# A change to a kernel

A Trainium2 kernel in Tile. Each change is traced through the code before it is run; then its result is given, and at the end why.

## The inputs

From the reference program:

~~~python
D_MODEL = 1024
BATCH = 1
SEQ = 512
DEPTH = 2
N_MIXERS = 2
N_A_LAYERS = (DEPTH + 1) // 2
N_B_LAYERS = DEPTH // 2
DIL_CONFIGS = ((128, 1), (512, 4), (2048, 16))
N_GROUPS = len(DIL_CONFIGS)
A_HEADS = 8
A_HEAD_DIM = 128
A_WIDTH = A_HEADS * A_HEAD_DIM
A_QKV_COLS = 3 * N_GROUPS * A_WIDTH
B_HEADS = 8
Q_LORA = 256
KV_LORA = 128
NOPE_DIM = 128
ROPE_DIM = 64
V_DIM = 128
QK_DIM = NOPE_DIM + ROPE_DIM
B_IN_COLS = Q_LORA + KV_LORA + ROPE_DIM
D_FF = 4 * D_MODEL
ROPE_THETA = 10000.0
EPS = 1e-6
Q_BLOCK = 128
NEG_FILL = -1e30
DEPTH_2 = 1
D_MIX = D_MODEL
D_ATTN = D_MIX // 2
D_LRU = D_MIX - D_ATTN
HEAD_DIM = 64
V_DIM_2 = 2 * HEAD_DIM
N_ATTN_HEADS = D_ATTN // V_DIM_2
N_LRU_BLOCKS = 8
LRU_BLOCK = D_LRU // N_LRU_BLOCKS
CONV_WIDTH = 4
CONV_PAD = (CONV_WIDTH // 2, CONV_WIDTH - 1 - CONV_WIDTH // 2)
LRU_C = 8.0
MIX_IN = 3 * D_ATTN + 2 * D_LRU
D_FF_2 = ((8 * D_MODEL // 3 + 127) // 128) * 128
N_SUB = 3
_first_inputs = second_inputs
def setup_inputs(seed=0):
    out = dict(first_inputs(seed))
    for name, value in second_inputs(seed + 1).items():
        if name != "x":
            out[name + "_2"] = value
    return out
def setup_inputs(seed=0):
    import zlib
    import numpy as np
    out = dict(_drawn_inputs(seed))
    spreads = {}
    factors = {'norm_mix': 3.663,
     'a_q_gain': 8.0,
     'a_k_gain': 8.0,
     'b_q_a_gain': 8.0,
     'b_kv_a_gain': 4.324,
     'b_q_gain': 8.0,
     'b_k_gain': 8.0,
     'b_ada_2': 4.08,
     'norm_g_2': 4.033,
     'lru_lambda_2': 25.167,
     'conv_w_2': 5.209,
     'conv_b_2': 8.0,
     'lru_w_gate_2': 5.924,
     'lru_b_gate_2': 8.0}
    for name, (base, spread) in spreads.items():
        noise = np.random.default_rng([zlib.crc32(name.encode()), seed]).standard_normal(out[name].shape)
        drawn = base * np.exp(spread * noise) if base else spread * noise
        out[name] = __import__('jax').numpy.asarray(drawn.astype(out[name].dtype))
    for name, factor in factors.items():
        out[name] = (out[name] * factor).astype(out[name].dtype)
    return out
~~~

## The kernel

This version passes the check below. Parts that the changes do not touch are left out, as marked.

~~~python
import math
import numpy as np
import concourse.bass as bass
import concourse.tile as tile
from concourse import mybir
from concourse.masks import make_identity
F32 = mybir.dt.float32
F32R = mybir.dt.float32r
I32 = mybir.dt.int32
AF = mybir.ActivationFunctionType
ALU = mybir.AluOpType
AX = mybir.AxisListType
DRAM = bass.MemoryType.DRAM
PSUM = bass.MemoryType.PSUM
P = 128
S = 512
NB = S // P
D = 1024
KD = D // P
EPS = 1e-6
NEG = -1e30
D_FF = 4096
D_FF2 = 2816
def constants():
    f4 = np.float32
    p = np.arange(P)
    blk = np.arange(NB)
    nat = blk[:, None] * P + p[None, :]
    kv0 = (nat + 64) % S
    g1 = 4 * p[None, :] + blk[:, None]
    def table(order, d):
        freqs = f4(10000.0) ** (-np.arange(0, d, 2, dtype=f4) / f4(d))
        ang = order.astype(f4)[..., None] * freqs.astype(f4)
        c, s = np.cos(ang), np.sin(ang)
        both = np.stack([np.concatenate([c, c], -1), np.concatenate([-s, s], -1)], 0)
        return np.ascontiguousarray(both.transpose(0, 2, 1, 3)).astype(f4)
    rope_a = np.stack([table(o, 128) for o in (nat, kv0, g1)], 0)
    rope_b = table(nat, 64)
    m0 = [np.where(np.abs(nat[b][:, None] - kv0[c % NB][None]) <= 64, 0.0, NEG)
          for b, c in ((0, -1), (0, 0), (1, 0), (1, 1), (3, 2), (3, 3))]
    m1 = np.where(np.abs(p[:, None] - p[None]) <= 64, 0.0, NEG)
    m2 = np.where(p[:, None] % 4 == p[None] % 4, 0.0, NEG)
    masks = np.concatenate(m0 + [m1, m2], 1).astype(f4)
    inv = (10000.0 ** (-np.arange(0, 64, 2, dtype=np.float64) / 64)).astype(f4)
    return {"k_rope_a": rope_a, "k_rope_b": rope_b, "k_masks": masks, "k_inv": inv}
def drain(gen):
    for _ in gen:
        pass
def chain(*gens):
    for g in gens:
        yield from g
class Ahead:
    def __init__(self, thunks):
        self.rest = iter(thunks)
        self.ready = next(self.rest)()
    def __call__(self):
        got, more = self.ready, next(self.rest, None)
        self.ready = more and more()
        return got
def weave(main, *sides):
    for _ in main:
        for s in sides:
            next(s, None)
class Net:
    def __init__(self, ctx, tc, a):
# ... lines 66 to 69 left out
        self.const = ent(tc.tile_pool(name="const", bufs=1))
        self.wp = ent(tc.tile_pool(name="wp", bufs=5))
        self.nrm = ent(tc.tile_pool(name="nrm", bufs=1))
        self.ps = ent(tc.tile_pool(name="ps", bufs=4, space=PSUM))
        self.dram = ent(tc.tile_pool(name="scr", bufs=1, space=DRAM))
        c = self.const
        self.ident = c.tile([P, P], F32, name="ident")
        make_identity(nc, self.ident)
        self.ones = c.tile([P, P], F32R, name="ones")
        nc.gpsimd.tensor_scalar(out=self.ones, in0=self.ident, scalar1=0.0, scalar2=1.0, op0=ALU.mult, op1=ALU.add)
        self.mhalf = c.tile([P, 16], F32, name="mhalf")
        nc.gpsimd.memset(self.mhalf, -0.5)
        self.x = c.tile([P, NB, D], F32, name="x_sb")
        self.hTh = c.tile([P, KD, S + 64], F32R, name="hTh")
        self.hTl = c.tile([P, KD, S + 64], F32R, name="hTl")
        self.lru = None
        self.late = []
    def weight(self, src, eng=None):
        nc = self.nc
        _, m, n = src.shape
        sz = m * n
        raw = self.wp.tile([P, 1024], F32, name="w_raw", tag="w_raw", bufs=3)
        r = raw[:, :sz].rearrange("p (a b) -> p a b", a=m)
        nc.sync.dma_start(out=r, in_=src)
        hi = self.wp.tile([P, 1024], F32R, name="w_hi", tag="w_hi")
        lo = self.wp.tile([P, 1024], F32R, name="w_lo", tag="w_lo")
        nc.scalar.copy(out=hi[:, :sz], in_=raw[:, :sz])
        (eng or nc.vector).tensor_tensor(out=lo[:, :sz], in0=raw[:, :sz], in1=hi[:, :sz].bitcast(F32), op=ALU.subtract)
        v = lambda t: t[:, :sz].rearrange("p (a b) -> p a b", a=m)
        return v(hi), v(lo)
    def cols(self, w, c0, n=256, eng=None):
        kt = w.shape[0] // P
        step = 1024 // n
        r = w.rearrange("(k p) n -> p k n", p=P)
        return [(k, self.weight(r[:, k:min(k + step, kt), c0:c0 + n], eng)) for k in range(0, kt, step)]
    def mm3(self, ps, lh, ll, rh, rl, start, stop):
        mm = self.nc.tensor.matmul
        mm(ps, lh, rl, start=start, stop=False)
        mm(ps, ll, rh, start=False, stop=False)
        mm(ps, lh, rh, start=False, stop=stop)
    def psum(self, tag, bufs):
        return self.ps.tile([P, 512], F32, name="ps_" + tag, tag=tag, bufs=bufs)
    def bank(self):
        return self.psum("mm", 4)
    def tbank(self):
        return self.psum("tr", 2)
    def abank(self):
        return self.psum("at", 2)
    def split(self, hi, lo, src):
        self.nc.scalar.copy(out=hi, in_=src)
        self.nc.vector.tensor_tensor(out=lo, in0=src, in1=hi.bitcast(F32), op=ALU.subtract)
    def linear_T(self, ps, tiles, c, n=P, hT=None, t0=0, tn=S):
        hh, hl = hT or (self.hTh, self.hTl)
        last = tiles[-1][0] + tiles[-1][1][0].shape[1] - 1
        for k0, (wh, wl) in tiles:
            for kk in range(wh.shape[1]):
                k = k0 + kk
                self.mm3(ps, wh[:, kk, c:c + n], wl[:, kk, c:c + n], hh[:, k, t0:t0 + tn], hl[:, k, t0:t0 + tn],
                         k == 0, k == last)
    def linear_N(self, ps, tiles, tok, c, n, hT=None):
        hh, hl = hT or (self.hTh, self.hTl)
        last = tiles[-1][0] + tiles[-1][1][0].shape[1] - 1
        for k0, (wh, wl) in tiles:
            for kk in range(wh.shape[1]):
                k = k0 + kk
                self.mm3(ps, tok(hh, k), tok(hl, k), wh[:, kk, c:c + n], wl[:, kk, c:c + n], k == 0, k == last)
    def halves(self, parts):
        banks = [self.bank() for _ in parts]
        for t0 in (0, S // 2):
            for ps, (wt, c) in zip(banks, parts):
                self.linear_T(ps[:, t0:t0 + S // 2], wt, c, t0=t0, tn=S // 2)
        return banks
    def bcast(self, row, name, bufs=2, pool=None, n=D):
        t = (pool or self.nrm).tile([P, n], F32, name=name, tag=name, bufs=bufs)
        self.nc.sync.dma_start(out=t, in_=row.partition_broadcast(P))
        return t
    def rpow(self, out, ms, eps=EPS):
        n = ms.shape[1]
        self.nc.gpsimd.tensor_scalar(out=ms, in0=ms, scalar1=eps, scalar2=None, op0=ALU.add)
        self.nc.gpsimd.tensor_tensor(out=out, in0=ms, in1=self.mhalf[:, :n], op=ALU.pow)
    def squares(self, ms, hf, src):
        self.nc.scalar.activation(out=self.junk(), in_=src, func=AF.Square, scale=1.0 / 32.0, accum_out=ms[:, hf:hf + 1])
    def row_rstd(self, ms):
        rs = self.nrm.tile([P, 1], F32, name="rs", tag="rs", bufs=4)
        self.nc.gpsimd.tensor_scalar(out=rs, in0=ms[:, 0:1], scalar1=ms[:, 1:2], scalar2=EPS, op0=ALU.add, op1=ALU.add)
        self.nc.gpsimd.tensor_tensor(out=rs, in0=rs, in1=self.mhalf[:, 0:1], op=ALU.pow)
        return rs
    def pair(self):
        return self.nrm.tile([P, 2], F32, name="ms", tag="ms", bufs=3 * NB)
    def norm_to_hT(self, gain, shift=None):
        nc = self.nc
        mss = [self.pair() for _ in range(NB)]
        def half(b, hf):
# ... lines 163 to 167 left out
            h = self.nrm.tile([P, D], F32, name="h_nrm", tag="h_nrm", bufs=2)
# ... lines 169 to 178 left out
    def flush(self, keep=0):
        while len(self.late) > keep:
            self.late.pop(0)()
    def to_T(self, h, b, j):
        nc = self.nc
        t = self.abank() if j else self.tbank()
        for q in range(4):
            nc.tensor.transpose(t[:, q * P:(q + 1) * P], h[:, (4 * j + q) * P:(4 * j + q + 1) * P], self.ident)
        v = t.rearrange("p (k t) -> p k t", k=4)
        ks, ts = slice(4 * j, 4 * j + 4), slice(b * P, (b + 1) * P)
        self.split(self.hTh[:, ks, ts], self.hTl[:, ks, ts], v)
    def ffn_relu(self, pool, w1, w2, fill):
        nc = self.nc
        nch = D_FF // 512
        def up(c):
            ah = pool.tile([P, 4, 512], F32R, name="ah", tag="ah")
            al = pool.tile([P, 4, 512], F32R, name="al", tag="al")
# ... lines 196 to 199 left out
            for j, wt in enumerate(wts):
                for m in range(2):
# ... lines 202 to 206 left out
                    r = pool.tile([P, 512], F32, name="r", tag="r", bufs=2)
                    a2 = pool.tile([P, 512], F32, name="a2", tag="a2", bufs=2)
# ... lines 209 to 212 left out
        def down(c, hid):
            wt = self.rows(w2, c * 4, 4)
            for _ in self.accumulate(hid, wt, self.add_x):
                next(fill, None)
        def last(hids):
            for _ in self.finish(w2, hids, lambda ps, b, hf: self.add_x(ps, b, hf, True)):
                next(fill, None)
        self.chunked(nch, up, down, last)
    def rows(self, w, k0, n):
        r = w.rearrange("(k p) n -> p k n", p=P)
        return [(k, self.weight(r[:, k0 + k:k0 + k + 1, :])) for k in range(n)]
    def accumulate(self, hid, wt, sink):
        ah, al = hid
        tok = lambda b: (lambda t, k: t[:, k, b * P:(b + 1) * P])
        for b in range(NB):
            for hf in range(2):
                ps = self.bank()
                self.linear_N(ps, wt, tok(b), hf * 512, 512, (ah, al))
                sink(ps, b, hf)
                yield
    def add_x(self, ps, b, hf, last=False):
        xs = self.x[:, b, hf * 512:(hf + 1) * 512]
        self.nc.vector.tensor_tensor(out=xs, in0=ps, in1=xs, op=ALU.add)
        if last:
            self.done(b, hf)
    def chunked(self, nch, up, down, last):
        prev = up(0)
        for c in range(1, nch):
            hid = up(c)
            if c < nch - 1:
                down(c - 1, prev)
                prev = hid
        last((prev, hid))
    def finish(self, w, hids, sink):
        r = w.rearrange("(k p) n -> p k n", p=P)
        n = 4 * len(hids)
        k0 = w.shape[0] // P - n
        for hf in range(2):
            cs = slice(hf * 512, (hf + 1) * 512)
            wt = [self.weight(r[:, k0 + k:k0 + k + 2, cs]) for k in range(0, n, 2)]
            for b in range(NB):
                ps = self.bank()
                bs = slice(b * P, (b + 1) * P)
                for k in range(n):
                    (ah, al), (wh, wl) = hids[k // 4], wt[k // 2]
                    self.mm3(ps, ah[:, k % 4, bs], al[:, k % 4, bs], wh[:, k % 2, :], wl[:, k % 2, :],
                             k == 0, k == n - 1)
                sink(ps, b, hf)
                yield
    def mixer_a(self, pool):
        nc, a = self.nc, self.a
        tabs = self.dram.tile([3, 2, 2, P, NB, P], F32, name="tab_a")
        masks = pool.tile([P, 1024], F32, name="masks", tag="masks", bufs=1)
        mask0 = [masks[:, 0:512], None, masks[:, 256:768]]
        mask12 = [None, masks[:, 768:896], masks[:, 896:1024]]
        w = a["a_w_qkv"][0]
        wo = a["a_w_o"][0].rearrange("(k p) n -> p k n", p=P)
        nat = lambda t, k, b: t[:, k, b * P:(b + 1) * P]
        shifted = lambda t, k, b: t[:, k, 64 + b * P:64 + (b + 1) * P]
        strided = lambda t, k, b: t[:, k, b:S:4]
        toks = [(nat, shifted, shifted), (strided,) * 3, (strided,) * 3]
        st_dram = self.dram.tile([4, 2, 4, S], F32, name="st_a")
        f_dram = self.dram.tile([4, 4, NB, P], F32, name="f_a")
        def table(qd, g, wh, cs, gb):
            t = pool.tile([P, NB, P], F32, name="tab", tag="tab", bufs=6)
            if qd:
                nc.sync.dma_start(out=t, in_=tabs[g, wh, cs])
                return t
            nc.sync.dma_start(out=t, in_=a["k_rope_a"][(wh, 2, 2)[g], cs])
            nc.gpsimd.tensor_tensor(out=t, in0=t, in1=gb[:, cs:cs + 1, :].to_broadcast([P, NB, P]), op=ALU.mult)
            nc.gpsimd.dma_start(out=tabs[g, wh, cs], in_=t)
            return t
        def tables(qd, g):
            tab = {}
            for wh in range(2):
                gb = None
                if qd == 0:
                    gain = a["a_q_gain" if wh == 0 else "a_k_gain"][0, g]
                    gb = pool.tile([P, 2, P], F32, name="gb", tag="pr", bufs=4)
                    nc.sync.dma_start(out=gb[:, 0, :], in_=gain.partition_broadcast(P))
                    nc.sync.dma_start(out=gb[:, 1, 0:64], in_=gain[64:128].partition_broadcast(P))
                    nc.sync.dma_start(out=gb[:, 1, 64:128], in_=gain[0:64].partition_broadcast(P))
                for cs in range(2):
                    tab[wh, cs] = table(qd, g, wh, cs, gb)
            return tab
        def rotate(u, wh, bp, ps, tab):
            heads = ps.rearrange("p (n d) -> p n d", d=P)
            ss = pool.tile([P, 4], F32, name="ss", tag="ss", bufs=4)
            t1 = pool.tile([P, 512], F32, name="t1", tag="t1", bufs=4)
            t2 = pool.tile([P, 512], F32, name="t2", tag="t2", bufs=1)
            sc = 1.0 if wh == 0 else 1.0 / math.sqrt(128.0)
            for n in range(4):
                nc.scalar.activation(out=t2[:, n * P:(n + 1) * P], in_=heads[:, n, :], func=AF.Square, scale=sc,
                                     accum_out=ss[:, n:n + 1])
            if wh == 0:
                self.rpow(u["rq"][:, 4 * bp:4 * bp + 4], ss, EPS * P)
                y = ps
            else:
                rk = pool.tile([P, 4], F32, name="rk", tag="rk", bufs=2)
                self.rpow(rk, ss)
                y = pool.tile([P, 512], F32, name="yk", tag="yk", bufs=1)
                for n in range(4):
                    nc.scalar.activation(out=y[:, n * P:(n + 1) * P], in_=heads[:, n, :], func=AF.Copy,
                                         scale=rk[:, n:n + 1])
            cb = tab[wh, 0][:, 2 * bp:2 * bp + 2, :].unsqueeze(2).to_broadcast([P, 2, 2, P])
            sb = tab[wh, 1][:, 2 * bp:2 * bp + 2, :].rearrange("p b (e i) -> p b e i", e=2)
            sb = sb.unsqueeze(2).to_broadcast([P, 2, 2, 2, 64])
            v4 = lambda t: t.rearrange("p (b h d) -> p b h d", b=2, h=2)
            v5 = lambda t: t.rearrange("p (b h e i) -> p b h e i", b=2, h=2, e=2)
            nc.vector.tensor_tensor(out=v4(t1), in0=v4(y), in1=cb, op=ALU.mult)
            nc.vector.tensor_tensor(out=v5(t2), in0=v5(y)[:, :, :, ::-1, :], in1=sb, op=ALU.mult)
            nc.vector.tensor_tensor(out=t1, in0=t1, in1=t2, op=ALU.add)
            return t1
        def turn(u, dst, pre):
            for h in range(2):
                t = self.tbank()
                for b in range(NB):
                    n = (b % 2) * 2 + h
                    nc.tensor.transpose(t[:, b * P:(b + 1) * P], pre[b // 2][:, n * P:(n + 1) * P], self.ident)
                o = pool.tile([P, S], F32, name=dst, tag=dst, bufs=3)
                nc.scalar.copy(out=o, in_=t)
                u[dst][h] = o
        def project(qd, g, u):
            wt = self.cols(w, g * D + qd * 256, eng=nc.gpsimd if (qd, g) == (0, 1) else None)
            tab = tables(qd, g)
            u["rq"] = pool.tile([P, 8], F32, name="rq", tag="rq", bufs=3)
            pre = {}
            for wh in range(3):
                if wh:
                    wt = self.cols(w, (wh * 3 + g) * D + qd * 256)
                if wh == 2:
                    u["v"] = pool.tile([P, NB, 256], F32, name="v", tag="v", bufs=2)
                for bp in range(2):
                    ps = self.bank()
                    for i in range(2):
                        b = 2 * bp + i
                        self.linear_N(ps[:, i * 256:(i + 1) * 256], wt, lambda t, k: toks[g][wh](t, k, b), 0, 256)
                        if i == 0:
                            yield
                    if wh == 2:
                        nc.scalar.copy(out=u["v"][:, 2 * bp:2 * bp + 2, :], in_=ps.rearrange("p (b n) -> p b n", b=2))
                    else:
                        pre[wh, bp] = rotate(u, wh, bp, ps, tab)
                    if wh == 1 and bp == 1:
                        turn(u, "qT", (pre[0, 0], pre[0, 1]))
                    yield
            u["kpre"] = (pre[1, 0], pre[1, 1])
        def softmax(u, g, h, s0, st):
            kpb = 1 if g else 2
            bpb = 4 // kpb
            nb, den = st[:, 0, h], st[:, 1, h]
            v = lambda t: t.rearrange("p (b k) -> p b k", b=bpb)
            qT, kT, rq = u["qT"][h], u["kT"][h], u["rq"].rearrange("p (b h) -> p h b", h=2)[:, h]
            sc = self.abank()
            for i in range(bpb):
                b = s0 + i
                lhs = qT[:, b * P:(b + 1) * P]
                if g or b:
                    k0 = (b if g else b - 1) * P
                    nc.tensor.matmul(sc[:, i * kpb * P:(i + 1) * kpb * P], lhs, kT[:, k0:k0 + kpb * P],
                                     start=True, stop=True)
                else:
                    nc.tensor.matmul(sc[:, 0:P], lhs, kT[:, 384:512], start=True, stop=True)
                    nc.tensor.matmul(sc[:, P:256], lhs, kT[:, 0:P], start=True, stop=True)
            pr = pool.tile([P, 512], F32, name="pr", tag="pr", bufs=4)
            mx = pool.tile([P, NB], F32, name="mx", tag="mx", bufs=4)
            mk = mask12[g].unsqueeze(1).to_broadcast([P, NB, P]) if g else v(mask0[s0])
            nc.vector.tensor_tensor(out=v(pr), in0=v(sc), in1=mk, op=ALU.add)
            bs = slice(s0, s0 + bpb)
            nc.vector.tensor_reduce(out=mx[:, bs], in_=v(pr), axis=AX.X, op=ALU.max, negate=True)
            nc.vector.tensor_tensor(out=nb[:, bs], in0=mx[:, bs], in1=rq[:, bs], op=ALU.mult)
            for i in range(bpb):
                b = s0 + i
                nc.scalar.activation(out=v(pr)[:, i, :], in_=v(pr)[:, i, :], func=AF.Exp, bias=nb[:, b:b + 1],
                                     scale=rq[:, b:b + 1], accum_out=den[:, b:b + 1])
            return pr
        def flip(pr):
            t = self.tbank()
            for n in range(4):
                nc.tensor.transpose(t[:, n * P:(n + 1) * P], pr[:, n * P:(n + 1) * P], self.ident)
            pt = pool.tile([P, 512], F32, name="pt", tag="pt", bufs=2)
            nc.scalar.copy(out=pt, in_=t)
            return pt
        def values(u, g, h, pts):
            kpb = 1 if g else 2
            pv = self.abank()
            for b in range(NB):
                for i in range(kpb):
                    n = b * kpb + i
                    nc.tensor.matmul(pv[:, b * P:(b + 1) * P],
                                     u["v"][:, (b if g else (b - 1 + i) % NB), h * P:(h + 1) * P],
                                     pts[n // 4][:, (n % 4) * P:(n % 4 + 1) * P], start=i == 0, stop=i == kpb - 1)
            return pv
        def attend_strided(qd, g, u, og):
            turn(u, "kT", u["kpre"])
            yield
            st = pool.tile([P, 2, 2, NB], F32, name="st", tag="st", bufs=3)
            prs = []
            for h in range(2):
                prs.append(softmax(u, g, h, 0, st))
                yield
            nc.sync.dma_start(out=st_dram[qd, g - 1].rearrange("n (p b) -> p n b", b=NB),
                              in_=st.rearrange("p s h b -> p (s h) b"))
            pts = []
            for h in range(2):
                pts.append(flip(prs[h]))
                yield
                yield
            for h in range(2):
                pv = values(u, g, h, [pts[h]])
                o = pool.tile([P, S], F32, name="og", tag="og", bufs=4)
                nc.scalar.copy(out=o.rearrange("p (m r) -> p r m", r=4), in_=pv.rearrange("p (r m) -> p r m", r=4))
                og[g, h] = o
                yield
                yield
        def attend_local(qd, u, og):
            turn(u, "kT", u["kpre"])
            s = pool.tile([P, 2, 2, 8], F32, name="cs", tag="cs", bufs=1)
            nc.sync.dma_start(out=s.rearrange("p g s n -> p (g s n)"),
                              in_=st_dram[qd].rearrange("g n (b p) -> p (g n b)", p=P))
            yield
            st = pool.tile([P, 2, 2, NB], F32, name="st", tag="st", bufs=3)
            prs = []
            for h in range(2):
                for s0 in (0, 2):
                    prs.append(softmax(u, 0, h, s0, st))
                    yield
            own = st.rearrange("p s h b -> p s (h b)")
            T = lambda n, name: pool.tile([P, n, 8], F32, name=name, tag=name, bufs=1)
            lo, e, dn = T(1, "clo"), T(3, "ce"), T(3, "cd")
            tt = nc.vector.tensor_tensor
            tt(out=lo[:, 0], in0=s[:, 0, 0], in1=s[:, 1, 0], op=ALU.min)
            tt(out=lo[:, 0], in0=lo[:, 0], in1=own[:, 0], op=ALU.min)
            tt(out=e[:, 0:2], in0=lo.to_broadcast([P, 2, 8]), in1=s[:, :, 0], op=ALU.subtract)
            tt(out=e[:, 2], in0=lo[:, 0], in1=own[:, 0], op=ALU.subtract)
            nc.scalar.activation(out=e, in_=e, func=AF.Exp)
            tt(out=dn[:, 0:2], in0=e[:, 0:2], in1=s[:, :, 1], op=ALU.mult)
            tt(out=dn[:, 2], in0=e[:, 2], in1=own[:, 1], op=ALU.mult)
            tt(out=lo[:, 0], in0=dn[:, 0], in1=dn[:, 1], op=ALU.add)
            tt(out=lo[:, 0], in0=lo[:, 0], in1=dn[:, 2], op=ALU.add)
            nc.vector.reciprocal(out=lo, in_=lo)
            tt(out=e, in0=e, in1=lo.to_broadcast([P, 3, 8]), op=ALU.mult)
            t = self.tbank()
            nc.tensor.transpose(t[0:16, 0:P], e[:, 0:2].rearrange("p g n -> p (g n)"), self.ident)
            row = pool.tile([16, P], F32, name="crow", tag="crow", bufs=1)
            nc.scalar.copy(out=row, in_=t[0:16, 0:P])
            nc.sync.dma_start(out=f_dram[qd].rearrange("n b p -> (n b) p"), in_=row)
            fs = {}
            for h in range(2):
                for g in (1, 2):
                    f = pool.tile([P, S], F32, name="f", tag="f", bufs=3)
                    nc.sync.dma_start(out=f, in_=f_dram[qd, (g - 1) * 2 + h].rearrange("b p -> (b p)").partition_broadcast(P))
                    fs[g, h] = f
            yield
            for h in range(2):
                pts = []
                for n in range(2):
                    pr = prs[2 * h + n]
                    for i in range(2):
                        b = 2 * n + i
                        nc.vector.tensor_scalar(out=pr[:, i * 256:(i + 1) * 256], in0=pr[:, i * 256:(i + 1) * 256],
                                                scalar1=e[:, 2, h * NB + b:h * NB + b + 1], scalar2=None, op0=ALU.mult)
                    pts.append(flip(pr))
                    yield
                pv = values(u, 0, h, pts)
                for g in (1, 2):
                    tt(out=og[g, h], in0=og[g, h], in1=fs[g, h], op=ALU.mult)
                    tt(out=og[g, h], in0=og[1, h] if g == 2 else pv, in1=og[g, h], op=ALU.add)
                oh = pool.tile([P, S], F32R, name="oh", tag="oh", bufs=2)
                ol = pool.tile([P, S], F32R, name="ol", tag="ol", bufs=2)
                self.split(oh, ol, og[2, h])
                u["o", h] = (oh, ol)
                yield
        side, post = iter(()), iter(())
        for qd in range(4):
            og = {}
            for g in (1, 2, 0):
                u = {"qT": [None, None], "kT": [None, None]}
                for _ in project(qd, g, u):
                    next(post, None)
                    next(side, None)
                if g == 1 and qd == 0:
                    nc.sync.dma_start(out=masks, in_=a["k_masks"])
                    for t in (self.hTh, self.hTl):
                        nc.scalar.copy(out=t[:, :, S:S + 64], in_=t[:, :, 0:64].bitcast(F32))
                drain(side)
                drain(post)
                if g:
                    side = attend_strided(qd, g, u, og)
                else:
                    side = attend_local(qd, u, og)
                if g == 1 and qd in (1, 2):
                    post = self.out_pair(wo, qd - 1, last)
                if g == 0 and qd == 3:
                    post = self.out_pair(wo, 2, last)
                if g == 0:
                    last = u
# ... lines 510 to 514 left out
        drain(side)
        drain(self.out_pair(wo, 3, last))
    def out_pair(self, wo, pr, u):
        wt = [self.weight(wo[:, 2 * pr + i:2 * pr + i + 1, :]) for i in range(2)]
        nat = lambda h, e, b: u["o", h][e][:, b * P:(b + 1) * P]
        for b in range(NB):
            for hf in range(2):
                ps = self.bank()
                for h, (wh, wl) in enumerate(wt):
                    c = slice(hf * 512, (hf + 1) * 512)
                    self.mm3(ps, nat(h, 0, b), nat(h, 1, b), wh[:, 0, c], wl[:, 0, c], h == 0, h == 1)
                self.add_x(ps, b, hf, pr == 3)
                yield
    def mixer_b(self, pool):
        nc, a = self.nc, self.a
        T = lambda shape, name, bufs, dt=F32: pool.tile(shape, dt, name=name, tag=name, bufs=bufs)
        nat = lambda t, k, b: t[:, k, b * P:(b + 1) * P]
        blk = lambda b: (lambda t, k: nat(t, k, b))
        gqa = self.bcast(a["b_q_a_gain"][0], "gqa", 1, pool, 256)
        gkva = self.bcast(a["b_kv_a_gain"][0], "gkva", 1, pool, 128)
        tab, gn = {}, {}
        for n, name in (("q", "b_q_gain"), ("k", "b_k_gain")):
            gain = a[name][0]
# ... lines 538 to 552 left out
        wt = self.cols(a["b_w_in"][0], 0, 448)
# ... lines 554 to 577 left out
        wo = a["b_w_o"][0].rearrange("(k p) n -> p k n", p=P)
        def prep(pr, u):
            wkt = [(2, self.weight(wkv[:, pr * 512:(pr + 1) * 512].unsqueeze(1)))]
            qn, kn = (self.nrm.tile([P, D], F32, name="h_nrm", tag="h_nrm", bufs=2).rearrange(
# ... lines 582 to 586 left out
            def turned(n, h):
                src, srcr = {"q": (qn, qr), "k": (kn, krh)}[n]
                t = self.tbank()
                for b in range(NB):
                    s = src[:, b, h, :] if h < 2 else srcr[:, b].rearrange("p h d -> p (h d)")
                    nc.tensor.transpose(t[:, b * P:(b + 1) * P], s, self.ident)
                hi, lo = T([P, S], f"{n}Th", 4, F32R), T([P, S], f"{n}Tl", 4, F32R)
                self.split(hi, lo, t)
                u[n, h] = (hi, lo)
# ... lines 596 to 639 left out
        def scores(u, h, b):
# ... lines 641 to 654 left out
            return pr
        def turn(h, b, pr):
            t = self.tbank()
            for c in range(4):
                nc.tensor.transpose(t[:, c * P:(c + 1) * P], pr[:, c * P:(c + 1) * P], self.ident)
            ks, bs = slice(0, 4), slice(b * P, (b + 1) * P)
            self.split(self.hTh[:, ks, bs], self.hTl[:, ks, bs], t.rearrange("p (c t) -> p c t", c=4))
        def values(u, h):
            ps = self.bank()
            for c in range(4):
                self.mm3(ps, u["vh"][:, c, h, :], u["vl"][:, c, h, :], self.hTh[:, c, 0:S],
                         self.hTl[:, c, 0:S], c == 0, c == 3)
            o = T([P, S], "boh", 3, F32R), T([P, S], "bol", 3, F32R)
            self.split(o[0], o[1], ps)
            u["o", h] = o
# ... lines 670 to 676 left out
        kg, kt = T([P, NB, 64], "kg", 1), T([P, NB, 64], "sqj", 1)
# ... lines 678 to 680 left out
        for _ in range(9):
# ... lines 682 to 684 left out
        for slot in range(4 * 8 + 4):
# ... lines 686 to 704 left out
    def ada_steps(self, pool, part):
        nc, a = self.nc, self.a
        if part == 0:
            self.ada = self.dram.tile([9, D], F32, name="ada")
            self.cond = self.const.tile([P, KD], F32, name="cond")
# ... lines 710 to 713 left out
        T = lambda n, name, bufs, dt=F32: pool.tile([n, 512], dt, name=name, tag=name, bufs=bufs)
        for n in range(9 * part, 9 * part + 9):
# ... lines 716 to 724 left out
            for k0 in range(0, KD, 2):
                raw = pool.tile([P, 2, 512], F32, name="ada_w", tag="ada_w", bufs=2)
# ... lines 727 to 764 left out
        def half(b, hf, y):
            c = slice(hf * 512, (hf + 1) * 512)
            self.squares(mss[b], hf, y[:, c])
            (nc.vector if hf else nc.gpsimd).tensor_tensor(out=y[:, c], in0=y[:, c], in1=gate[:, c], op=ALU.mult)
            if hf == 0:
                return
            rs = self.row_rstd(mss[b])
            for n in range(2):
                c = slice(n * 512, (n + 1) * 512)
                xs = self.x[:, b, c]
                nc.vector.scalar_tensor_tensor(out=xs, in0=y[:, c], scalar=rs, in1=xs, op0=ALU.mult, op1=ALU.add)
                self.done(b, n)
        return half
    def swiglu(self, pool, j, w_in, w_out):
        nc = self.nc
        gate = self.bcast(self.ada[3 * j + 2], "gate", 1, pool)
        y = pool.tile([P, NB, D], F32, name="y", tag="y", bufs=1)
        add = self.residual(gate)
        chunks = [(0, 2)] + [(c, 4) for c in range(2, D_FF2 // P, 4)]
        def up(c):
            k0, n = chunks[c]
            ah = pool.tile([P, 4, 512], F32R, name="gh", tag="gh")
            al = pool.tile([P, 4, 512], F32R, name="gl", tag="gl")
            for i in range(n // 2):
# ... lines 789 to 792 left out
                for m in range(2):
# ... lines 794 to 799 left out
                    r = pool.tile([P, 512], F32, name="sg", tag="sg", bufs=2)
# ... lines 801 to 803 left out
            return ah, al
        def sink(c, last=False):
            def go(ps, b, hf):
                ys = y[:, b, hf * 512:(hf + 1) * 512]
                if c:
                    nc.vector.tensor_tensor(out=ys, in0=ps, in1=ys, op=ALU.add)
                else:
                    nc.scalar.copy(out=ys, in_=ps)
                if last:
                    add(b, hf, y[:, b, :])
            return go
        def down(c, hid):
            k0, n = chunks[c]
            drain(self.accumulate(hid, self.rows(w_out, k0, n), sink(c)))
        self.chunked(len(chunks), up, down, lambda hids: drain(self.finish(w_out, hids, sink(1, True))))
    def lru_constants(self, pool):
        nc, a = self.nc, self.a
        K = lambda shape, name: self.const.tile(shape, F32, name=name)
        T = lambda shape, name: pool.tile(shape, F32, name=name, tag=name, bufs=1)
        gb, cw, cb = K([P, 4, 4], "gbias"), K([P, 4, 4], "cw"), K([P, 4], "cb")
# ... lines 824 to 848 left out
    def recurrence(self, pool, ahead, rec):
        nc, a = self.nc, self.a
        v, act, pl = nc.vector, nc.scalar.activation, nc.gpsimd
        gb, cw, cb, pos, ngt = self.lru
        T = lambda n, bufs, cols=S: pool.tile([P, cols], F32, name=n, tag=n, bufs=bufs)
        wv = a["lru_w_gate_2"][0].rearrange("d g (c e) i j -> e i (d g) c j", e=2)
        xcs, gws = {}, {}
        def project_x(c2):
            gw = pool.tile([P, 4, 2, P], F32, name="gw", tag="gw", bufs=1)
# ... lines 858 to 919 left out
        def project_y(c2):
            wy = ahead()
            for m in range(2):
                c = 2 * c2 + m
                py = self.bank()
                self.linear_T(py, wy, m * P)
                gy = T("xp", 1, S + 3)[:, 0:S]
                act(out=gy, in_=py, func=AF.Gelu_apprx_tanh)
                v.tensor_tensor(out=rec[:, c, :], in0=rec[:, c, :], in1=gy, op=ALU.mult)
                yield
        return project_x, scans, project_y
    def rope_c(self, pool):
        nc, a = self.nc, self.a
        v = nc.vector
        T = lambda shape, name, dt=F32: pool.tile(shape, dt, name=name, tag=name, bufs=1)
# ... lines 935 to 944 left out
        c1 = 6.28125
# ... lines 946 to 951 left out
        cos, sin = (self.const.tile([P, NB, 64], F32, name=n) for n in ("cosc", "sinc"))
# ... lines 953 to 964 left out
        lam = self.const.tile([P, 1], F32, name="lamd")
# ... lines 966 to 968 left out
        sg = self.const.tile([P, P], F32, name="sgc")
# ... lines 970 to 972 left out
    def mixer_c(self, pool):
        nc, a, tc = self.nc, self.a, self.tc
        v = nc.vector
        T = lambda shape, name, bufs, dt=F32: pool.tile(shape, dt, name=name, tag=name, bufs=bufs)
# ... lines 977 to 980 left out
        nat = lambda t, k, b: t[:, k, b * P:(b + 1) * P]
        qkv = [[wh * 512 + hp * 256 for wh in range(3)] for hp in range(2)]
        ahead = Ahead([lambda c0=c0: self.cols(w, c0)
                       for c0 in qkv[0][:1] + [1536] + qkv[0][1:] + [1792] + qkv[1] + [2048, 2304]])
        def project(hp, u):
            u["v"] = T([P, NB, 256], "cv", 2)
            for wh in range(3):
                wt = ahead()
                pre = []
                for bp in range(2):
                    ps = self.bank()
                    for i in range(2):
                        b = 2 * bp + i
                        self.linear_N(ps[:, i * 256:(i + 1) * 256], wt, lambda t, k: nat(t, k, b), 0, 256)
                    if wh == 2:
                        nc.scalar.copy(out=u["v"][:, 2 * bp:2 * bp + 2, :], in_=ps.rearrange("p (b n) -> p b n", b=2))
                        yield
                        continue
                    t1, t2 = T([P, 512], "ct1", 2), T([P, 512], "ct2", 1)
                    v4 = lambda t: t.rearrange("p (b m d) -> p b m d", b=2, m=4)
                    v5 = lambda t: t.rearrange("p (b m e i) -> p b m e i", b=2, m=4, e=2)
                    bs = slice(2 * bp, 2 * bp + 2)
                    cb = cos[:, bs, :].unsqueeze(2).to_broadcast([P, 2, 4, 64])
                    sb = sin[:, bs, :].rearrange("p b (e i) -> p b e i", e=2).unsqueeze(2)
                    v.tensor_tensor(out=v4(t1), in0=v4(ps), in1=cb, op=ALU.mult)
                    v.tensor_tensor(out=v5(t2), in0=v5(ps)[:, :, :, ::-1, :], in1=sb.to_broadcast([P, 2, 4, 2, 32]),
                                    op=ALU.mult)
                    v.tensor_tensor(out=t1, in0=t1, in1=t2, op=ALU.add)
                    pre.append(t1)
                    yield
                if wh < 2:
                    for h in range(2):
                        t = self.tbank()
                        for b in range(NB):
                            n = (b % 2) * 256 + h * P
                            nc.tensor.transpose(t[:, b * P:(b + 1) * P], pre[b // 2][:, n:n + P], self.ident)
                        n = "qk"[wh]
                        hi, lo = T([P, S], f"c{n}h", 3, F32R), T([P, S], f"c{n}l", 3, F32R)
                        self.split(hi, lo, t)
                        u[n, h] = (hi, lo)
                    yield
        def scores(ap, u, h, b):
# ... lines 1023 to 1029 left out
            mx = ap.tile([P, 2], F32, name="cmx", tag="cmx", bufs=4)
            den = ap.tile([P, 2], F32, name="cden", tag="cden", bufs=4)
            pr = [ap.tile([P, S], F32, name="cp", tag="cp", bufs=3) for m in range(2)]
# ... lines 1033 to 1043 left out
        def values(ap, u, h, b, pr, po):
            t = self.tbank()
            for c in range(4):
                nc.tensor.transpose(t[:, c * P:(c + 1) * P], pr[:, c * P:(c + 1) * P], self.ident)
            wt = ap.tile([P, S], F32, name="cwt", tag="cwt", bufs=1)
            nc.scalar.copy(out=wt, in_=t)
            for c in range(4):
                nc.tensor.matmul(po[:, b * P:(b + 1) * P], wt[:, c * P:(c + 1) * P], u["v"][:, c, h * P:(h + 1) * P],
                                 start=c == 0, stop=c == 3)
        def finish(ap, hd, po):
            ss = ap.tile([P, 4], F32, name="css", tag="css", bufs=2)
# ... lines 1055 to 1059 left out
            rs = ap.tile([P, 4], F32, name="crs", tag="crs", bufs=2)
# ... lines 1061 to 1097 left out
        with tc.tile_pool(name="catt", bufs=1, reuse_waits="tile") as ap:
            with tc.tile_pool(name="lru", bufs=1, reuse_waits="tile") as lp:
# ... lines 1100 to 1114 left out
            with tc.tile_pool(name="cout", bufs=1, reuse_waits="tile") as op:
                y = op.tile([P, NB, D], F32, name="cy")
# ... lines 1117 to 1120 left out
                for k in range(2):
                    self.split(self.hTh[:, k, 0:S], self.hTl[:, k, 0:S], att[:, k, :])
                def out(k0):
                    wt = self.rows(wm, k0, 4)
                    for b in range(NB):
# ... lines 1126 to 1139 left out
def body(ctx, tc, a, out, stages=None):
# ... lines 1141 to 1144 left out
    for n, st in enumerate(stages):
        after = (stages + (None,))[n + 1]
        with tc.tile_pool(name="st" + st, bufs=2, reuse_waits="tile") as pool:
            tag, bufs = {"A": ("t2", 1), "B": ("bpr", 3), "F": ("r", 2), "G": ("sg", 2), "C": ("ct2", 1)}[st[0]]
            net.junk = lambda: pool.tile([P, 512], F32, name=tag, tag=tag, bufs=bufs)
# ... lines 1150 to 1174 left out
            if net.lru is None:
                with tc.tile_pool(name="ctab", bufs=1, reuse_waits="tile") as tp:
# ... lines 1177 to 1184 left out
def kernel(**inputs):
    from contextlib import ExitStack
    import concourse.bacc as bacc
    from concourse.bass_utils import run_bass_kernel_spmd
    nc = bacc.Bacc("TRN2", target_bir_lowering=False, num_devices=1)
    arrays = {k: np.ascontiguousarray(v) for k, v in inputs.items()}
    arrays.update(constants())
    aps = {k: nc.dram_tensor(k, v.shape, mybir.dt.from_np(v.dtype), kind="ExternalInput").ap()
           for k, v in arrays.items()}
    out = nc.dram_tensor("out_0_dram", (1, S, D), F32, kind="ExternalOutput").ap()
# ... lines 1195 to 1200 left out
~~~

## The check

Each version is built for the chip and then run in the instruction-level simulator with its race detector on. The run must end, and the outputs must be finite and agree with the reference within bounds. A version can fail by a data race, a semaphore race, a deadlock, NaN or inf, wrong values, a read of memory that it has not written, or a refusal by the build. The simulator fills memory that was never written with NaN and refuses most reads of bytes that still belong to an earlier tile. Tile gives a tile its slot at its first write; tiles of one tag take their slots in the order in which the code first writes them, while other ready work may be reordered; a deadlock over slots is found when the kernel is built.

## Change 1, to the kernel above

~~~diff
--- before.py
+++ after.py
@@ -84,13 +84,15 @@
         self.hTl = c.tile([P, KD, S + 64], F32R, name="hTl")
         self.lru = None
         self.late = []
-    def weight(self, src, eng=None):
+    def weight(self, *srcs, eng=None):
         nc = self.nc
-        _, m, n = src.shape
+        _, m, n = srcs[0].shape
+        n *= len(srcs)
         sz = m * n
         raw = self.wp.tile([P, 1024], F32, name="w_raw", tag="w_raw", bufs=3)
-        r = raw[:, :sz].rearrange("p (a b) -> p a b", a=m)
-        nc.sync.dma_start(out=r, in_=src)
+        r = raw[:, :sz].rearrange("p (a c b) -> p a c b", a=m, c=len(srcs))
+        for c, src in enumerate(srcs):
+            nc.sync.dma_start(out=r[:, :, c, :], in_=src)
         hi = self.wp.tile([P, 1024], F32R, name="w_hi", tag="w_hi")
         lo = self.wp.tile([P, 1024], F32R, name="w_lo", tag="w_lo")
         nc.scalar.copy(out=hi[:, :sz], in_=raw[:, :sz])
@@ -101,7 +103,7 @@
         kt = w.shape[0] // P
         step = 1024 // n
         r = w.rearrange("(k p) n -> p k n", p=P)
-        return [(k, self.weight(r[:, k:min(k + step, kt), c0:c0 + n], eng)) for k in range(0, kt, step)]
+        return [(k, self.weight(r[:, k:min(k + step, kt), c0:c0 + n], eng=eng)) for k in range(0, kt, step)]
     def mm3(self, ps, lh, ll, rh, rl, start, stop):
         mm = self.nc.tensor.matmul
         mm(ps, lh, rl, start=start, stop=False)
@@ -270,7 +272,7 @@
         nat = lambda t, k, b: t[:, k, b * P:(b + 1) * P]
         shifted = lambda t, k, b: t[:, k, 64 + b * P:64 + (b + 1) * P]
         strided = lambda t, k, b: t[:, k, b:S:4]
-        toks = [(nat, shifted, shifted), (strided,) * 3, (strided,) * 3]
+        toks = nat, shifted, shifted
         st_dram = self.dram.tile([4, 2, 4, S], F32, name="st_a")
         f_dram = self.dram.tile([4, 4, NB, P], F32, name="f_a")
         def table(qd, g, wh, cs, gb):
@@ -323,40 +325,104 @@
             nc.vector.tensor_tensor(out=v5(t2), in0=v5(y)[:, :, :, ::-1, :], in1=sb, op=ALU.mult)
             nc.vector.tensor_tensor(out=t1, in0=t1, in1=t2, op=ALU.add)
             return t1
-        def turn(u, dst, pre):
+        def rotate_pair(u, b, ps, tab):
+            heads = ps.rearrange("p (n d) -> p n d", d=P)
+            ss = pool.tile([P, 4], F32, name="ss", tag="ss", bufs=4)
+            t1 = pool.tile([P, 512], F32, name="t1", tag="t1", bufs=4)
+            t2 = pool.tile([P, 512], F32, name="t2", tag="t2", bufs=1)
+            for n in range(4):
+                nc.scalar.activation(out=t2[:, n * P:(n + 1) * P], in_=heads[:, n, :], func=AF.Square,
+                                     scale=1.0 if n < 2 else 1.0 / math.sqrt(128.0), accum_out=ss[:, n:n + 1])
+            rk = pool.tile([P, 4], F32, name="rk", tag="rk", bufs=2)
+            self.rpow(u["rq"][:, 2 * b:2 * b + 2], ss[:, 0:2], EPS * P)
+            self.rpow(rk[:, 0:2], ss[:, 2:4])
+            yk = pool.tile([P, 512], F32, name="yk", tag="yk", bufs=1)
+            for n in range(2):
+                nc.scalar.activation(out=yk[:, n * P:(n + 1) * P], in_=heads[:, 2 + n, :], func=AF.Copy,
+                                     scale=rk[:, n:n + 1])
+            v3 = lambda t: t.rearrange("p (h d) -> p h d", h=2)
+            v4 = lambda t: t.rearrange("p (h e i) -> p h e i", h=2, e=2)
+            for wh, y in enumerate((ps[:, 0:256], yk[:, 0:256])):
+                c = slice(wh * 256, wh * 256 + 256)
+                cb = tab[wh, 0][:, b:b + 1, :].to_broadcast([P, 2, P])
+                sb = tab[wh, 1][:, b, :].rearrange("p (e i) -> p e i", e=2).unsqueeze(1).to_broadcast([P, 2, 2, 64])
+                nc.vector.tensor_tensor(out=v3(t1[:, c]), in0=v3(y), in1=cb, op=ALU.mult)
+                nc.vector.tensor_tensor(out=v4(t2[:, c]), in0=v4(y)[:, :, ::-1, :], in1=sb, op=ALU.mult)
+            nc.vector.tensor_tensor(out=t1, in0=t1, in1=t2, op=ALU.add)
+            return t1
+        def turn(u, dst, pick):
             for h in range(2):
                 t = self.tbank()
                 for b in range(NB):
-                    n = (b % 2) * 2 + h
-                    nc.tensor.transpose(t[:, b * P:(b + 1) * P], pre[b // 2][:, n * P:(n + 1) * P], self.ident)
+                    nc.tensor.transpose(t[:, b * P:(b + 1) * P], pick(b, h), self.ident)
                 o = pool.tile([P, S], F32, name=dst, tag=dst, bufs=3)
                 nc.scalar.copy(out=o, in_=t)
                 u[dst][h] = o
-        def project(qd, g, u):
-            wt = self.cols(w, g * D + qd * 256, eng=nc.gpsimd if (qd, g) == (0, 1) else None)
+        wr = w.rearrange("(k p) n -> p k n", p=P)
+        def wide(c0, c1, eng=None):
+            return [(k, self.weight(wr[:, k:k + 2, c0:c0 + 256], wr[:, k:k + 2, c1:c1 + 256], eng=eng))
+                    for k in range(0, KD, 2)]
+        def both(wt, bp):
+            banks = [self.bank(), self.bank()]
+            for k0, (wh, wl) in wt:
+                for i, ps in enumerate(banks):
+                    for kk in range(2):
+                        k, b = k0 + kk, 2 * bp + i
+                        self.mm3(ps, strided(self.hTh, k, b), strided(self.hTl, k, b), wh[:, kk, :], wl[:, kk, :],
+                                 k == 0, k == KD - 1)
+                if k0 < KD - 2:
+                    yield
+            yield banks
+        def project_strided(qd, g, u, vs):
+            c0 = g * D + qd * 256
+            wt = wide(c0, 3 * D + c0, nc.gpsimd if (qd, g) == (0, 1) else None)
             tab = tables(qd, g)
             u["rq"] = pool.tile([P, 8], F32, name="rq", tag="rq", bufs=3)
+            pre = []
+            for bp in range(2):
+                for banks in both(wt, bp):
+                    if banks:
+                        pre += [rotate_pair(u, 2 * bp + i, ps, tab) for i, ps in enumerate(banks)]
+                    yield
+            u["pre"] = lambda wh: lambda b, h: pre[b][:, (2 * wh + h) * P:(2 * wh + h + 1) * P]
+            if g == 1:
+                wt = wide(7 * D + qd * 256, 8 * D + qd * 256)
+                v12 = pool.tile([P, NB, 512], F32, name="v12", tag="v12", bufs=1)
+                for bp in range(2):
+                    for banks in both(wt, bp):
+                        for i, ps in enumerate(banks or ()):
+                            nc.scalar.copy(out=v12[:, 2 * bp + i, :], in_=ps)
+                        yield
+                vs[1], vs[2] = v12[:, :, 0:256], v12[:, :, 256:512]
+            u["v"] = vs[g]
+        def project(qd, u):
+            wt = self.cols(w, qd * 256)
+            tab = tables(qd, 0)
+            u["rq"] = pool.tile([P, 8], F32, name="rq", tag="rq", bufs=3)
             pre = {}
+            pick = lambda wh: lambda b, h: pre[wh, b // 2][:, ((b % 2) * 2 + h) * P:((b % 2) * 2 + h + 1) * P]
             for wh in range(3):
                 if wh:
-                    wt = self.cols(w, (wh * 3 + g) * D + qd * 256)
+                    wt = self.cols(w, wh * 3 * D + qd * 256)
                 if wh == 2:
-                    u["v"] = pool.tile([P, NB, 256], F32, name="v", tag="v", bufs=2)
+                    u["v"] = pool.tile([P, NB, 256], F32, name="v", tag="v", bufs=1)
                 for bp in range(2):
                     ps = self.bank()
                     for i in range(2):
                         b = 2 * bp + i
-                        self.linear_N(ps[:, i * 256:(i + 1) * 256], wt, lambda t, k: toks[g][wh](t, k, b), 0, 256)
+                        self.linear_N(ps[:, i * 256:(i + 1) * 256], wt, lambda t, k: toks[wh](t, k, b), 0, 256)
                         if i == 0:
                             yield
+                    if wh == bp == 0:
+                        yield
                     if wh == 2:
                         nc.scalar.copy(out=u["v"][:, 2 * bp:2 * bp + 2, :], in_=ps.rearrange("p (b n) -> p b n", b=2))
                     else:
                         pre[wh, bp] = rotate(u, wh, bp, ps, tab)
                     if wh == 1 and bp == 1:
-                        turn(u, "qT", (pre[0, 0], pre[0, 1]))
+                        turn(u, "qT", pick(0))
                     yield
-            u["kpre"] = (pre[1, 0], pre[1, 1])
+            u["pre"] = pick
         def softmax(u, g, h, s0, st):
             kpb = 1 if g else 2
             bpb = 4 // kpb
@@ -404,8 +470,9 @@
                                      pts[n // 4][:, (n % 4) * P:(n % 4 + 1) * P], start=i == 0, stop=i == kpb - 1)
             return pv
         def attend_strided(qd, g, u, og):
-            turn(u, "kT", u["kpre"])
-            yield
+            for wh, n in enumerate("qk"):
+                turn(u, n + "T", u["pre"](wh))
+                yield
             st = pool.tile([P, 2, 2, NB], F32, name="st", tag="st", bufs=3)
             prs = []
             for h in range(2):
@@ -417,16 +484,14 @@
             for h in range(2):
                 pts.append(flip(prs[h]))
                 yield
-                yield
             for h in range(2):
                 pv = values(u, g, h, [pts[h]])
                 o = pool.tile([P, S], F32, name="og", tag="og", bufs=4)
                 nc.scalar.copy(out=o.rearrange("p (m r) -> p r m", r=4), in_=pv.rearrange("p (r m) -> p r m", r=4))
                 og[g, h] = o
                 yield
-                yield
         def attend_local(qd, u, og):
-            turn(u, "kT", u["kpre"])
+            turn(u, "kT", u["pre"](1))
             s = pool.tile([P, 2, 2, 8], F32, name="cs", tag="cs", bufs=1)
             nc.sync.dma_start(out=s.rearrange("p g s n -> p (g s n)"),
                               in_=st_dram[qd].rearrange("g n (b p) -> p (g n b)", p=P))
@@ -485,10 +550,10 @@
                 yield
         side, post = iter(()), iter(())
         for qd in range(4):
-            og = {}
+            og, vs = {}, {}
             for g in (1, 2, 0):
                 u = {"qT": [None, None], "kT": [None, None]}
-                for _ in project(qd, g, u):
+                for _ in project_strided(qd, g, u, vs) if g else project(qd, u):
                     next(post, None)
                     next(side, None)
                 if g == 1 and qd == 0:
@@ -1186,7 +1251,7 @@
     from contextlib import ExitStack
     import concourse.bacc as bacc
     from concourse.bass_utils import run_bass_kernel_spmd
-    nc = bacc.Bacc("TRN2", target_bir_lowering=False, num_devices=1)
+    nc = bacc.Bacc("TRN2", target_bir_lowering=False, num_devices=1, dynamic_dma_scratch_size=8192)
     arrays = {k: np.ascontiguousarray(v) for k, v in inputs.items()}
     arrays.update(constants())
     aps = {k: nc.dram_tensor(k, v.shape, mybir.dt.from_np(v.dtype), kind="ExternalInput").ap()
~~~

### Trace

1. The hunks in order.
- `weight(*srcs, eng=None)`: several DMAs fill one `w_raw`; tags `w_raw` (3), `w_hi`, `w_lo` (5 each, from `wp` `bufs=5`).
- `cols`: passes `eng` by keyword.
- `toks`: now a single triple for group 0.
- `rotate_pair`, `turn(u, dst, pick)`: tags `ss`, `t1`, `t2`, `rk`, `yk`; tags `qT`, `kT`, PSUM tag `tr`.
- `wide`, `both`, `project_strided`: four weight tiles, two `mm` banks at a time, new tag `v12` (1 slot).
- `project`: group 0 only; `v` goes from 2 slots to 1; one extra `yield`.
- `attend_strided`: turns q and k, and loses two `yield`s.
- Driver: `vs` dictionary, choice of projection.
- `kernel`: `dynamic_dma_scratch_size=8192`.

2. `weight`. With one source, c=1 and the view is the old one with a unit axis. With two sources from `wide`, each source is [128, 2, 256], so m=2, n=512 and sz=1024. The source DMAs write columns 0:256 and 256:512 of each k, together all 1024 words. Does any caller still pass `eng` by position, where it would become a source? The printed callers `rows`, `finish`, `out_pair` and `prep` pass only a source, and `cols` uses the keyword. No unwritten byte results.

3. Columns of `wide`. q starts at `g*D + qd*256` and k at `3*D + c0`, matching the old `(wh*3+g)*D + qd*256` for wh=0 and 1. The value columns 7D and 8D are wh=2 with g=1 and g=2. `vs[1]`, `vs[2]` split `v12` accordingly. The indices agree.

4. `rotate_pair`. Heads 0 and 1 are q, heads 2 and 3 are k, for one block b. The four Squares fill all of `t2` and `ss`. `rq` columns 2b and 2b+1 match the reader's `"p (b h) -> p h b"`. `yk` columns 0:256 are written before they are read. Each vector product has one PSUM or SBUF data input and an SBUF table. GpSimd in `rpow` sees only SBUF tiles, which is what the Trainium skill's PSUM page requires of it. Both 256-column halves of `t1` and `t2` are written before the final add. It closes.

5. `t1` has 4 slots, and `pre` in a strided projection holds all four until both turns. Does the next projection ask for `t1` first? In `project_strided` the first `rotate_pair` follows three yields, and the side generator turns q at the first and k at the second. In `project` the first `rotate` follows `if i == 0: yield` and `if wh == bp == 0: yield`, again two side steps. The added yield closes this one.

6. `v12` and `v`. `v12` is written in g=1 after the first four yields. Its last reader is the g=2 attention, which runs beside the g=0 projection and is drained by `drain(side)` before the next quarter. `v` is written in g=0 and read by `attend_local` beside the next g=1 projection, which does not allocate `v`. One slot each suffices.

7. Space: `v12` adds 8192 bytes per partition and one fewer `v` returns 4096. The net growth of 4096 is small, and the scratch argument asks for a smaller carveout. No refusal follows from the printed lines.

8. PSUM `mm` and weight slots with the `post` generator. `if g == 1 and qd in (1, 2): post = self.out_pair(wo, qd - 1, last)` is reached after the g=1 projection, so at qd=1 `post` is stepped inside the g=2 `project_strided` loop. Lines 510 to 514 are left out; the driver as printed consumes `post` there through `next(post, None)`.

9. Weight slots at qd=1, g=2. Before the first yield, `wide` makes W0, W1, W2, W3, four of the five `w_hi`/`w_lo` slots. `both(wt, 0)` writes banks A0 and A1 with W0 and yields. The first `next(post)` runs `wt = [self.weight(...) for i in range(2)]`: O1 takes the fifth slot and O2 is a sixth tile. Which tile must go first? W0 to W3 are each read again in `both(wt, 1)`, since `for bp in range(2)` reuses the same `wt`. O1 is needed by every step of `out_pair`. The earliest possible release is therefore W0, after its matmuls at bp=1. Is that reachable without O2?

10. `mm` bank order. `both` at bp=0 yields after k0=0, 2 and 4, and a fourth time by `yield banks`. Each is passed on by `project_strided`, and the driver calls `next(post, None)` at each. Every post step takes one `self.bank()`. So the code's first-write order on tag `mm` is A0, A1, P1, P2, P3, P4, B0, B1, with four slots.
- A0, A1, P1, P2 fill the four slots.
- A0 and A1 need only W0 to W3, all available; the rotations release them, and P3 and P4 take their slots.
- B0 then needs one of P1 to P4 to finish.

11. Can any P finish? Each runs `for h, (wh, wl) in enumerate(wt)` with mm3 over h=0 (O1) and h=1 (O2), and only then `add_x` reads and releases the bank. All four need O2. O2 needs the release of W0, which needs the bp=1 matmuls into B0 and B1, and B0 needs a P bank. The cycle is O2 → W0 → B0 → P1..P4 → O2.

12. Could reordering escape? Other ready work may run ahead, such as A0 and A1 with W1 to W3, and that is already allowed for. B0 cannot be first written before P3 and P4, because tiles of one tag are first written in code order. If P1's h=0 matmul blocks earlier, progress only shrinks. Does the side generator use `mm`? `flip` and `turn` use `tbank`; `softmax` and `values` use `abank`; so it neither adds nor frees a bank here.

13. Why the earlier count differs: `cols` with n=256 has `step = 4`, giving two tiles per projection third; with O1 and O2 that is four of five, and the next third reuses the previous third's released tiles. `wide` doubles the live set to four and spans two bank rounds, giving six.

14. Remaining places. At qd=0, g=1 `post` is empty, and four W tiles followed by four value tiles drain in order, since the second set is made after both bp rounds. `attend_strided` with fewer yields stays in order, and its DMA of `st` into `st_dram` still precedes `attend_local`'s read, a dependency Tile tracks.

15. Weighing. The data paths, columns and new tags hold. The slot cycle of step 11 rests on printed counts (five weight slots, four `mm` banks, four post steps before B0) and is independent of timing, so it should appear when the slots are assigned at build, before any value is computed. The forecast is a deadlock first met at qd=1, g=2.

Verdict before the run: it deadlocks (chance of passing: 7 in 100).

### Result

The version deadlocked.

~~~text
DeadlockException: Deadlock detected!
Tile gain_8653 (needed by I-8654, InstDMACopy from kernel.py::146) is waiting for a slot of tag 'gain' (without tag= or offset=, a tile's tag is its name) of pool 'nrm' (bufs=2); all of that tag's slots are held by gain_190, gain_5910.
Tile tab_2307 (needed by I-2308, InstDMACopy from kernel.py::281) is waiting for a slot of tag 'tab' (without tag= or offset=, a tile's tag is its name) of pool 'stA' (bufs=6); all of that tag's slots are held by tab_1940, tab_1942, tab_1944, tab_1946, tab_2303, tab_2305.
Tile w_hi_1971 (needed by I-1973, InstTensorCopy from kernel.py::98) is waiting for a slot of tag 'w_hi' (without tag= or offset=, a tile's tag is its name) of pool 'wp' (bufs=5); all of that tag's slots are held by w_hi_1915, w_hi_1922, w_hi_1929, w_hi_1936, w_hi_1965.
Tile w_raw_2499 (needed by I-2500, InstDMACopy from kernel.py::95) is waiting for a slot of tag 'w_raw' (without tag= or offset=, a tile's tag is its name) of pool 'wp' (bufs=3); all of that tag's slots are held by w_raw_1969, w_raw_2291, w_raw_2297.
Tile ps_tr_2375 (needed by I-2376, InstMatmult from kernel.py::357) is waiting for a slot of tag 'tr' of pool 'ps' (bufs=2); all of that tag's slots are held by ps_tr_2337, ps_tr_2344.
Tile ps_mm_2140 (needed by I-2142, InstMatmult from kernel.py::109) is waiting for a slot of tag 'mm' of pool 'ps' (bufs=4); all of that tag's slots are held by ps_mm_1975, ps_mm_2009, ps_mm_2043, ps_mm_2118.
If the tiles on a line above must be live at the same time, raise bufs= for their tag or give some of them another tag.
  line 1260, in kernel: with tile.TileContext(nc) as tc:
~~~

## Trying a fix

Step 11 found it: `w_hi_1971` is O2; W0 to W3 (`w_hi_1915` to `w_hi_1936`) and O1 (`w_hi_1965`) hold the five slots. `ps_mm_2140`, B0, waits behind P1 to P4. Starting `out_pair` after g=2 keeps it beside `project`, which needs two weights.

~~~diff
--- before.py
+++ after.py
@@ -567,5 +567,5 @@
                 else:
                     side = attend_local(qd, u, og)
-                if g == 1 and qd in (1, 2):
+                if g == 2 and qd in (1, 2):
                     post = self.out_pair(wo, qd - 1, last)
                 if g == 0 and qd == 3:
~~~

Beside `project` the live weights are two plus O1 and O2, four of five, and each third's pair is dead before the next is made. One projection bank and one `out_pair` bank are live, of four. `last` still names the previous quarter, and its `oh` and `ol` are read before they are replaced. The pools do not grow. Remaining risks are a hidden space refusal over `v12` and the left-out driver lines. Chance of passing: 85 in 100.

The patched version passed the check.

The run confirms that the patch cures the fault: the build and the simulated check pass, with no space refusal; the version was not run on a chip. It gives up the overlap of `out_pair` with the g=2 projection at qd=1 and 2, and keeps `wide`, `both` and `v12`. The driver lines left out stay unread, so their effect is known only through the pass.

## Why change 1 failed

The rule that decides the case: a tile waits until a slot of its tag is free, and `wp` gives `w_hi` `bufs=5`. The tiles of a projection that are still to be read and those of the woven-in `out_pair` must fit together, or one must come free without the tile that waits; here W0 cannot, because of the cycle in step 11. Before the change `step = 1024 // n` gave two tiles per third, so with the two of `out_pair` four were live.

On a chip. The build stops while the instructions are being ordered, so no program exists and nothing reaches a chip.

The trace in hindsight. The forecast was right, by the real cause, and steps 9 to 11 decided it.

Step 6 is false in "written in g=1 after the first four yields": each `both` gives four yields and two rounds run first, so `v12` is created after eight and first written after eleven. Its lifetime argument still holds.

Step 8 left open whether the left-out lines 510 to 514 change how `post` is used; the result settles that `out_pair` does run beside the g=2 projection. That the `v` slot, the tables and the value paths hold is supported by the patched version, which shares those lines.

To carry over. When a change makes a generator keep more tiles of one tag live across its yields, add the tiles of that tag that the woven-in generator requests and compare the sum with the tag's `bufs`. Then check whether the release that is waited for needs a slot, such as a PSUM bank, that the woven-in generator holds until its waiting tile is written.
